# A change to a kernel

A Trainium2 kernel in raw Bass. Each change is traced through the code before it is run; then its result is given, and at the end why.

## The inputs

From the reference program:

~~~python
D_MODEL = 1024
BATCH = 1
SEQ = 512
DEPTH = 2
CHUNK = 64
N_MIXERS = 2
N_RWKV = (DEPTH + 1) // 2
N_MLSTM = DEPTH // 2
EPS = 1e-6
NEG = -1e30
RW_HEAD = 64
RW_HEADS = D_MODEL // RW_HEAD
LORA_W = 64
LORA_A = 64
LORA_G = 160
RW_SEGS = (D_MODEL, LORA_W, D_MODEL, D_MODEL, LORA_A, LORA_G)
RW_IN = sum(RW_SEGS)
GN_EPS = 64e-5
ML_HEADS = 8
ML_QK = D_MODEL // 2 // ML_HEADS
ML_V = D_MODEL // ML_HEADS
ML_QKW = 2 * ML_HEADS * ML_QK
ML_VW = ML_HEADS * ML_V
ML_IN = ML_QKW + 2 * ML_VW + 2 * ML_HEADS
CONV_W = 4
GATE_CAP = 15.0
D_FF = -(-(8 * D_MODEL) // (3 * 256)) * 256
N_RET_LAYERS = (DEPTH + 1) // 2
N_MLA_LAYERS = DEPTH // 2
ROPE_BASE = 10000.0
NORM_EPS = 1e-6
RET_HEADS = 4
RET_QK_DIM = D_MODEL // RET_HEADS
RET_V_DIM = 2 * RET_QK_DIM
RET_WIDTH = RET_HEADS * RET_V_DIM
RET_CHUNK = 128
MLA_HEADS = 16
MLA_NOPE = 128
MLA_ROPE = 64
MLA_V = 128
Q_LORA = 3 * D_MODEL // 4
KV_LORA = D_MODEL // 4
MLA_WIDTH = MLA_HEADS * MLA_V
Q_BLOCK = 128
PLE_DIM = 256
def setup_inputs(seed=0):
    out = dict(first_inputs(seed))
    for name, value in second_inputs(seed + 1).items():
        if name != "x":
            out[name + "_2"] = value
    return out
def setup_inputs(seed=0):
    import zlib
    import numpy as np
    out = dict(_drawn_inputs(seed))
    spreads = {}
    factors = {'rw_w2': 8.0,
     'rw_a0': 7.294,
     'rw_k_k': 6.302,
     'rw_k_a': 4.843,
     'rw_gn_w': 5.672,
     'rw_gn_b': 7.45,
     'ml_conv_b': 8.0,
     'ml_b_i': 23.401,
     'ml_hn_w': 4.421,
     'post_norm_g_2': 2.753,
     'ret_gn_g_2': 3.352,
     'mla_q_norm_g_2': 5.86,
     'mla_kv_norm_g_2': 3.603}
    for name, (base, spread) in spreads.items():
        noise = np.random.default_rng([zlib.crc32(name.encode()), seed]).standard_normal(out[name].shape)
        drawn = base * np.exp(spread * noise) if base else spread * noise
        out[name] = __import__('jax').numpy.asarray(drawn.astype(out[name].dtype))
    for name, factor in factors.items():
        out[name] = (out[name] * factor).astype(out[name].dtype)
    return out
~~~

## The kernel

This version passes the check below. Parts that the changes do not touch are left out, as marked.

~~~python
from contextlib import ExitStack
import numpy as np
import concourse.bass as bass
from concourse import mybir
F32 = mybir.dt.float32
F32R = mybir.dt.float32r
I32 = mybir.dt.int32
ALU = mybir.AluOpType
ACT = mybir.ActivationFunctionType
AX_X = mybir.AxisListType.X
P = 128
T = 512
# ... lines 13 to 21 left out
LORA, LORA_G = 64, 160
# ... lines 23 to 25 left out
MLA_HEADS, NOPE, ROPE, Q_LORA, KV_LORA, PLE = 16, 128, 64, 768, 256, 256
def columns(widths):
    out, at_ = {}, 0
    for name, n in widths:
        out[name] = (at_, at_ + n)
        at_ += n
    return out, at_
# ... lines 33 to 41 left out
        self.sem, self.n = sem, 0
# ... lines 43 to 60 left out
class Chip:
    def __init__(self, nc, ctx, io):
# ... lines 63 to 77 left out
        self.ident = self.keep("ident", [P, P])
# ... lines 79 to 86 left out
        self.bank = [ctx.enter_context(nc.psum_tensor(f"bank{n}", [P, 512], F32)) for n in range(8)]
# ... lines 88 to 117 left out
    def keep(self, name, shape, dt=F32):
        size = 1
        for n in shape[1:]:
            size *= n
        self.names += 1
        t = self.nc.alloc_sbuf_tensor_at(f"{name}_{self.names}", shape, dt, offset=self.top)
        self.top += (size * 4 + 31) // 32 * 32
        assert self.top <= self.limit, (name, self.top)
        return t
# ... lines 127 to 154 left out
    def pe_features(self, pe, b0, u0, n, kt, rhs, before=None, split=None):
        cols = 2 * P
        def split_body(i, s):
# ... lines 158 to 160 left out
            for j in range(2):
                for k in range(kt):
                    if before and s == 0 and j == 0:
                        before(k)
                    mm = three(pe, self.pair(u0 + s)[j][:, :], parts, k, slice(j * P, (j + 1) * P), rhs(k),
# ... lines 166 to 181 left out
    def pe_first(self, pe, b, u, kt, rhs, before, split):
# ... lines 183 to 185 left out
        for k in range(kt):
            before(k)
            for j in range(2):
                mm = three(pe, self.pair(u)[j][:, :], parts, k, slice(j * P, (j + 1) * P), rhs(k),
# ... lines 190 to 192 left out
    def pe_tokens(self, pe, b0, u0, n, kt, lhs, before=None, split=None):
        cols = 2 * P
        def split_body(i, s):
# ... lines 196 to 198 left out
            for j in range(2):
                for half in range(2):
                    tok = slice((2 * j + half) * P, (2 * j + half + 1) * P)
                    out = self.pair(u0 + s)[j][:, half * cols:(half + 1) * cols]
# ... lines 203 to 210 left out
        def body(i, s):
# ... lines 212 to 214 left out
            for j in range(2):
                for half in range(2):
                    for k in range(kt):
                        if before and s == 0 and j == 0 and half == 0:
                            before(k)
                        tok = (2 * j + half) * P
                        mm = pe.matmul(self.pair(u0 + s)[j][:, half * cols:(half + 1) * cols],
# ... lines 222 to 225 left out
    def pe_long(self, pe, b0, u0, tiles, halves, kt, rhs, before=None, split=None):
        per = 2 * halves
        step = 8 // per if per == 4 else 2
        def group(i, r):
            for tile in range(2):
                for half in range(halves):
                    s = r * per + tile * halves + half
# ... lines 233 to 237 left out
                    if tile == 0 and half == 0:
                        self.wait_pair(pe, u0 + r, i) if step == 4 else self.wait_pair2(pe, u0 + r, i)
                    w = self.ring[:, (b0 + s) % SLOTS, 0:kt * P].rearrange("p (k n) -> p k n", k=kt)
                    for k in range(kt):
                        kk = half * kt + k
# ... lines 243 to 245 left out
                        if split:
                            mm = three(pe, self.pair(u0 + r)[tile][:, :], parts, k, slice(0, P), rhs(kk), *ends)
# ... lines 248 to 261 left out
class Split:
    def __init__(self, chip, b0, n, offset=None):
# ... lines 264 to 278 left out
    def low(self, pool, b, i=0, cols=SLOT):
        pool.wait_ge(self.rounded.sem, self.rounded.of(self.place(b)) + 4 * i)
        pool.tensor_tensor(self.c.ring_low[:, b % SLOTS, 0:cols], self.c.ring[:, b % SLOTS, 0:cols],
                           self.high_buf[:, b % 2, 0:cols].bitcast(F32), ALU.subtract).then_inc(self.rest.sem, 1)
    def wait(self, pe, b, i=0):
# ... lines 284 to 287 left out
class Norm:
    def __init__(self, chip, src, dst, tiles, gain, shift=None, bank=4, rstd=None, squares=None,
                 high=None, low=None, rooted=False):
# ... lines 291 to 294 left out
        self.gain, self.shift, self.bank = gain, shift, chip.bank[bank]
# ... lines 296 to 337 left out
    def vector(self, dve, each=None):
# ... lines 339 to 342 left out
        sem = self.scaled[0] if self.shift or self.high else self.normed[0]
        def rest(k):
            dve.wait_ge(self.rounded[0], self.rounded[1] + k + 1)
            high = self.high(k).bitcast(F32)
            if self.shift:
                dve.scalar_tensor_tensor(out=self.low(k), in0=self.dst(k), scalar=self.shift(k), in1=high,
                                         op0=ALU.add, op1=ALU.subtract).then_inc(self.normed[0], 1)
            else:
                dve.tensor_tensor(self.low(k), self.dst(k), high, ALU.subtract).then_inc(self.normed[0], 1)
# ... lines 352 to 363 left out
class Step:
    def __init__(self, chip, name, results, tally=None):
        tally = tally or chip.step_tally()
        self.name, self.sem, self.base = name, tally.sem, tally.take(results)
    def of(self, k):
        return self.base + k + 1
# ... lines 370 to 372 left out
        self.sem = tally.sem
# ... lines 374 to 378 left out
        chip.entries[chip.phase] = self
# ... lines 380 to 387 left out
        chip.tail = self
# ... lines 389 to 436 left out
        chip.entries[chip.phase] = self
# ... lines 438 to 441 left out
class RawTail:
# ... lines 443 to 449 left out
        chip.tail = self
# ... lines 451 to 453 left out
        nxt, S = self.next(), len(self.scales)
# ... lines 455 to 461 left out
    def tile_vector(self, dve, n):
        nxt, S = self.next(), len(self.scales)
        dve.wait_ge(nxt.rounded.sem, nxt.rounded.of(n))
        dve.scalar_tensor_tensor(out=nxt.low(n), in0=self.c.x[:, n, :], scalar=nxt.gain(n),
                                 in1=nxt.high(n).bitcast(F32), op0=ALU.mult, op1=ALU.subtract)\
# ... lines 467 to 475 left out
        S = len(self.scales)
# ... lines 477 to 506 left out
CHUNK = 64
# ... lines 508 to 520 left out
        chip.floor = chip.top
def head_group(n):
    return slice(32 * (n % 4), 32 * (n % 4) + 32)
# ... lines 524 to 527 left out
def spread_heads(chip, pe, out, n, rows):
    g, col = head_group(n), 32 * (n % 4) + 2 * (n // 4)
    for h in range(2):
        mm = pe.matmul(out[h * HEAD:(h + 1) * HEAD, :], chip.ident[g, col + h:col + h + 1].to_broadcast([32, HEAD]),
                       rows[g, :], start=True, stop=True)
    return mm
def rwkv_project(chip):
    chip.limit = SBUF
# ... lines 536 to 587 left out
    def tensor(pe):
# ... lines 589 to 615 left out
        def first(k, n):
            return three(pe, chip.pair(u_r + n // 2)[n % 2][:, :], parts[n // 2], k, slice(n % 2 * P, (n % 2 + 1) * P),
# ... lines 618 to 636 left out
        def head_sums(bank, products, step, half, done):
            for n in range(4 * half, 4 * half + 4):
# ... lines 639 to 652 left out
        for k in range(KD):
            for j, s in enumerate("wa"):
                pe.wait_ge(mixed.sem, mixed.of(order[s] * KD + k))
                half = slice(j * LORA, (j + 1) * LORA)
                mm = pe.matmul(chip.pair(u_wa)[0][half, :], w[:, k, half], raw[s][:, k, :],
# ... lines 658 to 661 left out
        def spread(half):
            for n in range(4 * half, 4 * half + 4):
                if half:
# ... lines 665 to 668 left out
        low_rank_tile(b_g, chip.pair(u_g)[0][:, :], slice(0, P), "g")
        pe.wait_ge(kk_inverse.sem, kk_inverse.of(1))
        spread(0)
        low_rank_tile(b_g, chip.pair(u_g)[1][0:LORA_G - P, :], slice(P, LORA_G), "g")
# ... lines 673 to 676 left out
        for n in range(KD):
            chip.wait_pair(pe, u_l + n)
            for j in ((0, 1) if n < KD - 1 else (1, 0)):
                half = slice(j * LORA, (j + 1) * LORA)
                mm = pe.matmul(chip.pair(u_l + n)[j][:, :], w[half, n * P:(n + 1) * P], low_rank[half, :],
# ... lines 682 to 803 left out
    def vector(dve):
# ... lines 805 to 808 left out
        def scale_pair(i):
            cols = slice(KD + 2 * i, KD + 2 * i + 2)
# ... lines 811 to 817 left out
        def shift_pair(i):
            cols = slice(2 * i, 2 * i + 2)
# ... lines 820 to 829 left out
        def rest(s, k):
            dve.wait_ge(x_rounded.sem, x_rounded.of(rounds[s] * KD + k))
            dve.tensor_tensor(xs_low[s][:, k, :], raw[s][:, k, :], xs_high[s][:, k, :].bitcast(F32), ALU.subtract)\
# ... lines 833 to 868 left out
        for half in range(2):
            for n in range(4 * half, 4 * half + 4):
                rest("v", n)
            for n in range(4 * half, 4 * half + 4):
# ... lines 873 to 882 left out
        for n in range(KD):
# ... lines 884 to 887 left out
            dve.tensor_scalar(product(n), f.kb[:, n, :], 1.0, chip.v("k_a")[:, n:n + 1], ALU.subtract, ALU.mult)\
# ... lines 889 to 897 left out
    def gpsimd(pool):
        for n in range(2):
            pool.wait_ge(first_rounded.sem, first_rounded.of(n))
            pool.tensor_tensor(w_first_low[:, n, :], w_first[:, n, :], w_first_high[:, n, :].bitcast(F32),
                               ALU.subtract).then_inc(first_rest.sem, 1)
# ... lines 903 to 923 left out
    def __init__(self, chip, name, per, pairs=KD):
        self.per = per
        self.step = Step(chip, "ch_" + name, per * pairs)
        self.sem = self.step.sem
    def wait(self, eng, p, k=None):
        eng.wait_ge(self.sem, self.step.of(p * self.per + (self.per - 1 if k is None else k)))
def rwkv_chunks(chip):
# ... lines 931 to 935 left out
    chip.top = chip.x_offset
# ... lines 937 to 939 left out
    chip.top = low_top
# ... lines 941 to 953 left out
    prod_, half = chip.keep("block_product", [64, 512]), chip.keep("block_half", [64, 8, 8])
# ... lines 955 to 961 left out
    s_mm, masked = per("s_mm", 4), per("masked", 4)
# ... lines 963 to 981 left out
    def rows(h):
        return slice(64 * h, 64 * h + 64)
# ... lines 984 to 987 left out
    def chunk(c):
        return slice(c * CHUNK, (c + 1) * CHUNK)
# ... lines 990 to 993 left out
    def tensor(pe):
        pe.wait_ge(cleared.sem, cleared.of(2))
        def scores(p, part):
            for n in range(4):
                c = 4 * part + n
                for h in range(2):
                    mm = pe.matmul(chip.bank[4 + 2 * part + h][:, n * P:(n + 1) * P].rearrange("p (a t) -> p a t", a=2),
                                   bk[rows(h), c, :], f.all[rows(h), 0:5:4, p, chunk(c)], start=True, stop=True)
                    if n == 3:
                        mm.then_inc(s_mm.sem, 1)
# ... lines 1004 to 1012 left out
        def keys(p):
            for c in range(NC_):
                mm = pe.transpose(chip.bank[6 + c // 4][:, (c % 4) * P:(c % 4 + 1) * P], bk[:, c, :], chip.ident[:, :])
                if c % 4 == 3:
                    mm.then_inc(bk_mm.sem, 1)
        def rows_and_values(p):
            for n in range(4):
                mm = pe.transpose(chip.bank[4][:, n * P:(n + 1) * P], f.nkk[:, p, n * P:(n + 1) * P], chip.ident[:, :])
            mm.then_inc(av_mm.sem, 1)
            for n in range(3):
                pe.transpose(chip.bank[5][:, n * P:(n + 1) * P], f.v[:, p, CHUNK + n * P:CHUNK + (n + 1) * P],
                             chip.ident[:, :])
            pe.matmul(chip.bank[5][0:64, 3 * P:], f.v[:, p, chunk(7)], chip.ident[:, :], start=True, stop=True)
            pe.matmul(chip.bank[5][64:P, 3 * P:], f.v[:, p, chunk(0)], chip.ident[:, :], start=True, stop=True)\
# ... lines 1027 to 1243 left out
    def vector(dve):
# ... lines 1245 to 1249 left out
        def key(p):
# ... lines 1251 to 1256 left out
            two = bk[:, :, :].rearrange("p (c a) n -> p c (a n)", a=2).rearrange("p c (a n) -> p c a n", n=CHUNK)
            pairs_of = lambda ap: ap.rearrange("p (c a) n -> p c a n", a=2)
            dve.tensor_tensor(two[:, :, 0:4:3, :], pairs_of(systems(f.kb, p)), pairs_of(en[:, :, :]), ALU.mult)\
               .then_inc(keyed.sem, 1)
            dve.tensor_tensor(two[:, :, 1:3, :], pairs_of(systems(f.k, p)), pairs_of(en[:, :, :]), ALU.mult)\
# ... lines 1262 to 1285 left out
        def solve_corner(p):
# ... lines 1287 to 1291 left out
            dve.tensor_reduce(half[:, :, :], product, AX_X, ALU.add).then_inc(solved.sem, 1)
            solved.wait(dve, p, 15)
            dve.tensor_tensor(product, y_all[:, 0:8, 0:8].unsqueeze(2).to_broadcast([64, 8, 8, 8]),
                              half[:, :, :].rearrange("p k j -> p j k").unsqueeze(1).to_broadcast([64, 8, 8, 8]),
# ... lines 1296 to 1309 left out
        def mask(n):
# ... lines 1311 to 1313 left out
            for part in range(2):
                for h in range(2):
                    s_mm.wait(dve, n, 2 * part + h)
# ... lines 1317 to 1374 left out
    def gpsimd(pool):
# ... lines 1376 to 1391 left out
        for c in range(1, NC_):
            for g in range(2):
                u = 2 * c + g
                here = slice(half_pairs * g, half_pairs * (g + 1))
# ... lines 1396 to 1409 left out
    def sync(sp, phase):
# ... lines 1411 to 1416 left out
        def turn(p):
# ... lines 1418 to 1432 left out
        turn(0)
        for p in range(KD):
# ... lines 1435 to 1452 left out
            if p + 1 < KD:
                turn(p + 1)
# ... lines 1455 to 1460 left out
def rwkv_output(chip):
    chip.limit = SBUF - 8 * SLOT
# ... lines 1463 to 1543 left out
    def gpsimd(pool):
        split.low(pool, b_o)
        split.low(pool, b_o + 1)
        for n in range(KD):
            pool.wait_ge(z_rounded.sem, z_rounded.of(n))
            pool.tensor_tensor(z_low[:, n, :], z[:, n, :], z_high[:, n, :].bitcast(F32), ALU.subtract)\
# ... lines 1550 to 1589 left out
    chip.floor = chip.base_floor
# ... lines 1591 to 1601 left out
def ffn(chip, layer):
# ... lines 1603 to 1665 left out
    def vector(dve):
        def up(i, s):
# ... lines 1668 to 1673 left out
            dve.tensor_tensor(at(hid_low, 4 * i + s), one(prod[:, s % 2, :]),
                              at(hid_high, 4 * i + s).bitcast(F32), ALU.subtract).then_inc(rest.sem, 1)
# ... lines 1676 to 1722 left out
def mlstm(chip):
    m = 48
    H = ML_HEADS
    ST = T // P
# ... lines 1727 to 1745 left out
    rows = chip.keep("gate_rows", [40, 5, T])
# ... lines 1747 to 1766 left out
    dgm, ex = Step(chip, "ml_masked", H), Step(chip, "ml_exp", 7 * H)
    s_mm, wt = Step(chip, "ml_s_mm", 3 * H), Step(chip, "ml_weight", 3 * H)
# ... lines 1769 to 1772 left out
    half, og_ready = Step(chip, "ml_half", 2), Step(chip, "ml_og", H)
    z_mul, z_rounded, z_ready = Step(chip, "ml_z_product", H), Step(chip, "ml_z_rounded", H), Step(chip, "ml_z", H)
    OFF = {0: 4 * P, 2: 7 * P, 1: 8 * P}
    def part(hd):
        return slice(64 * (hd % 2), 64 * (hd % 2) + 64)
    def weight(hd, i, j):
        at_ = i * P if i == j else OFF[i] + (j - i - 1) * P
        return wts[:, hd % 2, at_:at_ + P]
# ... lines 1781 to 1786 left out
    def tensor(pe):
# ... lines 1788 to 1791 left out
        def gate_columns():
            pe.wait_ge(gate_v.sem, gate_v.of(4))
            for n in range(ST):
                mm = pe.matmul(chip.bank[7][:, n * H:(n + 1) * H], ee[:, n * P:(n + 1) * P], chip.ident[0:H, 0:H],
                               start=True, stop=True)
            mm.then_inc(cols_mm.sem, 1)
            for n in range(ST):
                mm = pe.matmul(chip.bank[6][:, n * H:(n + 1) * H], mt[:, n * P:(n + 1) * P], chip.ident[0:H, 0:H],
                               start=True, stop=True)
            mm.then_inc(cols_mm.sem, 1)
        def broadcast(hd):
            if hd >= 2:
                pe.wait_ge(bc_ready.sem, bc_ready.of(hd - 2))
            pe.matmul(chip.bank[4 + hd % 2][:, :], chip.ident[0:H, hd:hd + 1].to_broadcast([H, P]), mm_,
                      start=True, stop=True).then_inc(bc_mm.sem, 1)
        def scores(hd):
# ... lines 1808 to 1814 left out
            mm.then_inc(s_mm.sem, 1)
# ... lines 1816 to 1818 left out
            score(chip.bank[5][:, 3 * P:T], 2, 3 * P).then_inc(s_mm.sem, 1)
            if hd:
                pe.wait_ge(wt.sem, wt.of(3 * (hd - 1) + 2))
            score(chip.bank[6][:, 0:2 * P], 1, 2 * P).then_inc(s_mm.sem, 1)
# ... lines 1823 to 1835 left out
        def turn(hd):
# ... lines 1837 to 1839 left out
            for j in range(ST):
                mm = pe.transpose(turned_bank(hd)[:, j * P:(j + 1) * P], nd[:, j, 0:P], chip.ident[:, :])
            mm.then_inc(t_mm.sem, 1)
        def out_gate(hd):
# ... lines 1844 to 1851 left out
            for k in range(KD):
                mm = three(pe, chip.pair(u)[hd % 2][:, :], split.parts(b, KD, 2 * P), k,
                           slice(hd % 2 * P, (hd % 2 + 1) * P), parts(k), k == 0, k == KD - 1)
            mm.then_inc(chip.gemm_done, 1)
        def out_tile(n, first, last):
            b = b_w + n // 2
            for k in range(first, last):
                if n < 2:
                    pe.wait_ge(z_ready.sem, z_ready.of(k))
                mm = three(pe, chip.pair(u_w + n // 2)[n % 2][:, :], split.parts(b, KD, 2 * P), k,
                           slice(n % 2 * P, (n % 2 + 1) * P), z_parts(k), k == 0, k == KD - 1)
# ... lines 1863 to 1868 left out
        for k in range(KD):
            mm = three(pe, chip.pair(u_g)[0][0:40, :], split.parts(b_g, KD, 2 * P), k, slice(0, 40), parts(k),
# ... lines 1871 to 1887 left out
        for hd in range(H):
# ... lines 1889 to 1893 left out
            if hd:
                turn(hd - 1)
# ... lines 1896 to 1902 left out
        turn(H - 1)
# ... lines 1904 to 1912 left out
    def scalar(act):
# ... lines 1914 to 1951 left out
        def exponentials(hd):
# ... lines 1953 to 1959 left out
            for i in range(ST):
                act.activation(weight(hd, i, i), dg[:, hd % 2, i * P:(i + 1) * P], ACT.Exp,
                               bias=ecol[:, i, hd:hd + 1], scale=-1.0).then_inc(ex.sem, 1)
            for i in (0, 2, 1):
                act.activation(wts[:, hd % 2, OFF[i]:OFF[i] + (ST - 1 - i) * P], m_all[:, hd, (i + 1) * P:T], ACT.Exp,
                               bias=ecol[:, i, hd:hd + 1], scale=-1.0).then_inc(ex.sem, 1)
# ... lines 1966 to 1980 left out
        for hd in range(H):
# ... lines 1982 to 2009 left out
    def vector(dve):
# ... lines 2011 to 2029 left out
        dve.tensor_tensor_scan(lfc, ones_row[32:32 + H, :], lf, 0.0, ALU.mult, ALU.subtract).then_inc(gate_v.sem, 1)
# ... lines 2031 to 2033 left out
        dve.scalar_tensor_tensor(out=ee, in0=li, scalar=GATE_CAP, in1=bsum, op0=ALU.mult, op1=ALU.subtract)\
# ... lines 2035 to 2042 left out
        for hd in range(H):
            dve.wait_ge(bc_mm.sem, bc_mm.of(hd))
            dve.tensor_copy(m_all[:, hd, :], chip.bank[4 + hd % 2][:, :]).then_inc(bc_ready.sem, 1)
        def weigh(hd):
            w = wts[:, hd % 2, :]
            for n, (a, b, bank, done) in enumerate(((0, 4 * P, 4, 3), (4 * P, 8 * P, 5, 5), (8 * P, 10 * P, 6, 6))):
                dve.wait_ge(ex.sem, ex.of(7 * hd + done))
                dve.wait_ge(s_mm.sem, s_mm.of(3 * hd + n))
# ... lines 2051 to 2082 left out
        for hd in range(H):
# ... lines 2084 to 2092 left out
    def gpsimd(pool):
        def mask(hd):
            pool.wait_ge(bc_ready.sem, bc_ready.of(hd))
            if hd >= 2:
                pool.wait_ge(ex.sem, ex.of(7 * (hd - 2) + 3))
# ... lines 2098 to 2101 left out
        def root_of(hd):
# ... lines 2103 to 2108 left out
            if hd == 0:
                pool.wait_ge(half.sem, half.of(0))
            pool.tensor_tensor(root, root, cols[:, 6, :, :], ALU.pow).then_inc(power.sem, 1)
        def gate_of(hd):
            u = u_o + hd // 2
            pool.wait_ge(chip.pair_free[u % 2], 2 * (u // 2) + hd % 2 + 1)
            if hd == 0:
                pool.wait_ge(half.sem, half.of(1))
            pool.tensor_scalar(og[:, hd, :], og[:, hd, :], 1.0, hn[:, hd:hd + 1], ALU.add, ALU.mult)\
                .then_inc(og_ready.sem, 1)
        def rest_z(hd):
            pool.wait_ge(z_rounded.sem, z_rounded.of(hd))
            pool.tensor_tensor(z_low[:, hd, :], og[:, hd, :], z_high[:, hd, :].bitcast(F32), ALU.subtract)\
                .then_inc(z_ready.sem, 1)
        pool.memset(cols[:, 6, :, :], -0.5).then_inc(half.sem, 1)
        pool.tensor_scalar(hn[:, :], chip.v("hn_w"), 0.5, None, ALU.mult).then_inc(half.sem, 1)
# ... lines 2125 to 2130 left out
        for hd in range(H):
# ... lines 2132 to 2154 left out
class Rope:
    def __init__(self, chip, column):
        self.chip, self.column = chip, column
# ... lines 2158 to 2173 left out
    def vector(self, dve):
# ... lines 2175 to 2183 left out
        dve.tensor_scalar(n, n, ROUND, None, ALU.subtract).then_inc(r.sem, 1)
# ... lines 2185 to 2197 left out
        chip.post, self.chip, self.phase = self, chip, chip.phase
    def next(self):
        return self.chip.entries[self.phase + 1]
def retention(chip):
    ST, RH = T // P, RET_HEADS
# ... lines 2203 to 2218 left out
    turn = chip.keep("turned", [P, 4, T])
# ... lines 2220 to 2223 left out
    before = chip.tail
# ... lines 2225 to 2237 left out
    s_mm, wt = Step(chip, "ret_scores", RH * ST), Step(chip, "ret_weight", RH * ST)
# ... lines 2239 to 2243 left out
    def tensor(pe):
        h_parts = entry.parts
        def scores(hd):
            for i in range(ST):
# ... lines 2248 to 2253 left out
                mm.then_inc(s_mm.sem, 1)
# ... lines 2255 to 2274 left out
        for i in range(ST):
            mm = pe.matmul(chip.bank[6][:, i:i + 1], rho[:, i * P:(i + 1) * P], chip.ident[:, 0:1],
# ... lines 2277 to 2295 left out
        for r in range(4):
            chip.wait_pair(pe, u_o + r)
            for tile in range(2):
# ... lines 2299 to 2301 left out
                for n in range(2 * KD):
                    if b == b_o:
                        pe.wait_ge(z_rest.sem, z_rest.of(n))
                    mm = three(pe, chip.pair(u_o + r)[tile][:, :], parts, n, slice(0, P),
# ... lines 2306 to 2361 left out
    def gpsimd(pool):
        for b in range(b_g + 2, b_o + 2):
            split.low(pool, b)
        for n in range(RH * VT):
            pool.wait_ge(z_rounded.sem, z_rounded.of(n))
            pool.tensor_tensor(z_low[:, n, :], z[:, n, :], z_high[:, n, :].bitcast(F32), ALU.subtract)\
# ... lines 2368 to 2371 left out
    def vector(dve):
# ... lines 2373 to 2405 left out
        def rope_pair(pair):
            b, u = pairs[pair]
            for m in range(4):
                n = 4 * pair + m
                x1, x2 = chip.pair(u + m)[0][:, :], chip.pair(u + m)[1][:, :]
# ... lines 2411 to 2414 left out
                for r, (a, f) in enumerate(((x1, rope.cos), (x2, rope.sin), (x2, rope.cos), (x1, rope.sin))):
                    dve.tensor_tensor(turn[:, r, :], a, f[:, :], ALU.mult).then_inc(turned.sem, 1)
                dve.wait_ge(turned.sem, turned.of(4 * n + 3))
                dve.sem_inc(chip.pair_free[(u + m) % 2], 2)
                for a, op in enumerate((ALU.subtract, ALU.add)):
                    dve.tensor_tensor(dst[:, 2 * (m % 2) + a, :], turn[:, 2 * a, :], turn[:, 2 * a + 1, :], op)\
                       .then_inc(roped.sem, 1)
        def weights(hd):
            for i in range(ST):
                n = hd * ST + i
                dve.wait_ge(s_mm.sem, s_mm.of(n))
# ... lines 2426 to 2430 left out
        def finish(hd):
# ... lines 2432 to 2434 left out
            for j in range(VT):
                n = hd * VT + j
                dve.scalar_tensor_tensor(out=turn[:, j, :], in0=chip.bank[4 + j][:, :],
# ... lines 2438 to 2440 left out
                dve.tensor_tensor(z[:, n, :], z[:, n, :], turn[:, j, :], ALU.mult).then_inc(z_ready.sem, 1)
# ... lines 2442 to 2453 left out
class PleEntry:
# ... lines 2455 to 2470 left out
        chip.entries[chip.phase] = self
        split.prefetched = split.swapped = True
    def tensor(self, pe):
        chip = self.c
# ... lines 2475 to 2494 left out
        chip, a = self.c, self.a
# ... lines 2496 to 2532 left out
    def vector(self, dve):
# ... lines 2534 to 2544 left out
            dve.tensor_tensor(x[:, k, :], x[:, k, :], y[:, k, :], ALU.add).then_inc(self.x_ready.sem, 1)
        def low(k):
            dve.wait_ge(self.rounded.sem, self.rounded.of(k))
            dve.tensor_tensor(self.x_low[:, k, :], x[:, k, :], self.x_high[:, k, :].bitcast(F32), ALU.subtract)\
               .then_inc(self.rest.sem, 1)
        for k in range(KD):
            dve.wait_ge(self.y_ready.sem, self.y_ready.of(k))
            dve.tensor_tensor(y[:, k, :], y[:, k, :], self.rstd[:, :], ALU.mult).then_inc(self.scaled.sem, 1)
            add(k)
            if k:
                low(k - 1)
        low(KD - 1)
    def gpsimd(self, pool):
        self.split.low(pool, self.b_g + 1)
        self.split.low(pool, self.b_g)
    def wait(self, pe, k):
        pe.wait_ge(self.rest.sem, self.rest.of(k))
def ple(chip, layer):
    chip.top += 4 * KD * T
    x_high, x_low = (chip.keep("x_" + n, [P, KD, T], F32R) for n in ("high", "low"))
    sig = chip.keep("ple_gate", [P, 2, T])
    tail_offset = chip.top
    chip.top = chip.base_floor + 4 * 6 * KD * T
    pp = chip.keep("ple_proj", [P, KD, T])
    b_p, u_p = chip.take_blocks(1), chip.take_groups(4)
    b_g, u_g = chip.take_blocks(4), chip.take_groups(4)
    split = Split(chip, b_g, 4)
    entry = PleEntry(chip, layer, chip.top, split, b_p, u_p, b_g, x_high, x_low, pp)
    gate = Step(chip, "ple_gate", KD)
    prod, added = Step(chip, "ple_product", KD), Step(chip, "ple_added", KD)
    if layer == 0:
        tail = RawTail(chip, tail_offset, lambda eng, n: eng.wait_ge(added.sem, added.of(n)), (lambda n: 1.0,))
    else:
        tail, chip.out_ready = None, added
    def tensor(pe):
        def parts(k):
            return x_high[:, k, :], x_low[:, k, :]
        chip.pe_first(pe, b_g, u_g, KD, parts, lambda k: entry.wait(pe, k), split)
        chip.pe_features(pe, b_g + 1, u_g + 1, 3, KD, parts, split=split)
    def scalar(act):
        for n in range(KD):
            chip.wait_tile(act, b_g + n // 2, n % 2)
            if n >= 2:
                act.wait_ge(prod.sem, prod.of(n - 2))
            u = u_g + n // 2
            act.activation(sig[:, n % 2, :], chip.pair(u)[n % 2][:, :], ACT.Sigmoid).then_inc(gate.sem, 1)
            act.wait_ge(gate.sem, gate.of(n))
            act.sem_inc(chip.pair_free[u % 2], 1)
            if n in (1, 3):
                split.high(act, b_g + n // 2 + 2)
            if tail and n == 5:
                tail.next().split.high(act, tail.next().b0)
            if tail and n < KD - 1:
                tail.tile_scalar(act, n)
        if tail:
            tail.scalar(act)
    def gpsimd(pool):
        split.low(pool, b_g + 2)
        split.low(pool, b_g + 3)
        if tail:
            tail.gpsimd(pool)
    def vector(dve):
        for n in range(KD):
            dve.wait_ge(gate.sem, gate.of(n))
            dve.wait_ge(entry.copied.sem, entry.copied.of(n))
            dve.tensor_tensor(pp[:, n, :], pp[:, n, :], sig[:, n % 2, :], ALU.mult).then_inc(prod.sem, 1)
            dve.wait_ge(prod.sem, prod.of(n))
            dve.tensor_tensor(chip.x[:, n, :], chip.x[:, n, :], pp[:, n, :], ALU.add).then_inc(added.sem, 1)
            if tail:
                tail.tile_vector(dve, n)
    return tensor, scalar, vector, gpsimd
def mla(chip):
    ST, H = T // P, MLA_HEADS
    SCALE = float(NOPE + ROPE) ** -0.5
    QT, CT = Q_LORA // P, KV_LORA // P
    h_offset = chip.top
    qn, kn = chip.keep("q_nope", [P, 4, T]), chip.keep("k_nope", [P, 4, T])
    h_low, y = (chip.over(n, [P, KD, T], dt, h_offset) for n, dt in (("h_low", F32R), ("y", F32)))
    c_offset = chip.top
    c, c_high = chip.keep("latents", [P, QT + CT, T]), chip.keep("latents_high", [P, QT + CT, T], F32R)
# ... lines 2625 to 2631 stand in the diff
    z_offset = chip.top
    z = chip.keep("z", [P, H, T])
    z_low = chip.over("z_low", [P, H, T], F32R, z_offset)
    rope = Rope(chip, 1)
    turn_offset = chip.top
    turn = chip.keep("turned", [P, 4, T])
    o = chip.over("o", [P, 4, T], F32, turn_offset)
    probs_offset = chip.top
    pr = chip.keep("probs", [P, ST, T])
    pt = chip.keep("probs_t", [P, ST, T])
    h_high = chip.over("h_high", [P, KD, T], F32R, probs_offset)
    small = chip.keep("softmax_cols", [P, 2, 4 * ST])
    rho, rstd = chip.keep("rho", [P, T]), chip.keep("rstd", [P, T])
    before = chip.tail
    q_norm = Norm(chip, lambda n: c[:, n, :], lambda n: c[:, n, :], QT,
                  lambda n: chip.v("q_g")[:, n:n + 1], squares=lambda n: c_sq[:, n, :], rstd=rstd,
                  high=lambda n: c_high[:, n, :], low=lambda n: c_low[:, n, :])
    kv_norm = Norm(chip, lambda n: c[:, QT + n, :], lambda n: c[:, QT + n, :], CT,
                   lambda n: chip.v("kv_g")[:, n:n + 1], squares=lambda n: c_sq[:, QT + n, :], rstd=rope.ang,
                   bank=5, high=lambda n: c_high[:, QT + n, :], low=lambda n: c_low[:, QT + n, :])
    b_c, u_c = chip.take_blocks(4), chip.take_groups(4)
    b_r, u_r = chip.take_blocks(1), chip.take_groups(1)
    b_g, u_g = chip.take_blocks(8), chip.take_groups(8)
    quarters = [(chip.take_blocks(4), chip.take_groups(7)) for _ in range(4)]
    b_o, u_o = chip.take_blocks(8), chip.take_groups(4)
    split = Split(chip, b_c, b_o + 8 - b_c)
    entry = RawEntry(chip, split, b_c, lambda n: chip.v("pre_g")[:, KD + n:KD + n + 1], lambda n: h_high[:, n, :],
                     lambda n: h_low[:, n, :])
# ... lines 2660 to 2668 stand in the diff
    masked, top, negated = (Step(chip, "mla_" + n, H * ST) for n in ("masked", "max", "neg_max"))
    ex, inv, soft = (Step(chip, "mla_" + n, H * ST) for n in ("exp", "inverse", "softmax"))
    t_mm, t_copy = Step(chip, "mla_t_mm", H * ST), Step(chip, "mla_t_copy", H * ST)
    o_mm, o_copy = Step(chip, "mla_o_mm", H), Step(chip, "mla_o_copy", H)
    silu, z_ready = Step(chip, "mla_silu", H), Step(chip, "mla_z", H)
    z_rounded, z_rest = Step(chip, "mla_z_rounded", H), Step(chip, "mla_z_rest", H)
    post = Post(chip, y, split, b_o, u_o)
    def latent_parts(n):
        return c_high[:, n, :], c_low[:, n, :]
    def tensor(pe):
        h_parts = entry.parts
        chip.pe_first(pe, b_c, u_c, KD, h_parts, lambda n: entry.wait(pe, n), split)
        before.sums(pe, 4)
        chip.pe_features(pe, b_c + 1, u_c + 1, 3, KD, h_parts, split=split)
        chip.pe_features(pe, b_r, u_r, 1, KD, h_parts, split=split)
        chip.pe_features(pe, b_g, u_g, 4, KD, h_parts, split=split)
        q_norm.tensor(pe)
        kv_norm.tensor(pe)
        chip.pe_features(pe, b_g + 4, u_g + 4, 4, KD, h_parts, split=split)
        q_norm.wait(pe, QT - 1)
        kv_norm.wait(pe, CT - 1)
        for qt in range(4):
            b, u = quarters[qt]
            chip.pe_features(pe, b, u, 3, QT, latent_parts, split=split)
            split.wait(pe, b + 3)
            w_high, w_low = split.parts(b + 3, CT, 8 * P)
            for n in range(8):
                g = u + 3 + n // 2
                if n % 2 == 0:
                    chip.wait_pair(pe, g)
                out = chip.pair(g)[n % 2]
                for k in range(CT):
                    if n < 4:
                        mm = three(pe, out[:, :], (w_high, w_low), k, slice(n * P, (n + 1) * P),
                                   latent_parts(QT + k), k == 0, k == CT - 1)
                    else:
                        w_v = [a[:, k, 4 * P:8 * P] for a in (w_high, w_low)]
                        mm = three(pe, out[:, :], (c_high, c_low), QT + k, slice((n - 4) * P, (n - 3) * P),
                                   w_v, k == 0, k == CT - 1)
                if n < 7:
# ... lines 2709 to 2726 stand in the diff
                    if n >= 2:
                        pe.wait_ge(t_copy.sem, t_copy.of(n - 2))
# ... lines 2729 to 2736 stand in the diff
                for i in range(ST):
                    pe.wait_ge(t_copy.sem, t_copy.of(hd * ST + i))
                    mm = pe.matmul(chip.bank[2 + hd % 2][:, i * P:T], v[:, i, (hd % 4) * P:(hd % 4 + 1) * P],
                                   pt[:, i, i * P:T], start=(i == 0), stop=(i == ST - 1))
                mm.then_inc(o_mm.sem, 1)
            scores(4 * qt)
            for a in range(4):
                if a < 3:
                    scores(4 * qt + a + 1)
                values(4 * qt + a)
            pe.wait_ge(o_copy.sem, o_copy.of(4 * qt + 3))
        for r in range(4):
            for tile in range(2):
                split.wait(pe, b_o + 2 * r + tile)
                if tile == 0:
                    chip.wait_pair(pe, u_o + r)
                parts = split.parts(b_o + 2 * r + tile, H, P)
                for n in range(H):
                    if r == 0 and tile == 0:
                        pe.wait_ge(z_rest.sem, z_rest.of(n))
                    mm = three(pe, chip.pair(u_o + r)[tile][:, :], parts, n, slice(0, P),
                               (z_high[:, n, :], z_low[:, n, :]), n == 0, n == H - 1)
                mm.then_inc(chip.gemm_done, 2)
        post.next().tensor(pe)
    def scalar(act):
        rope.load(act)
        rope.scalar(act)
        act.wait_ge(before.mean.sem, before.mean.of(0))
        act.activation(rho[:, :], chip.bank[4][:, :], ACT.Sqrt, bias=chip.eps[:, :], scale=1.0 / D)\
           .then_inc(in_root.sem, 1)
        for n in range(4):
            split.high(act, b_c + n + 2)
        q_norm.square(act, ready=lambda n: act.wait_ge(lat.sem, lat.of(n)))
        kv_norm.square(act, ready=lambda n: act.wait_ge(lat.sem, lat.of(QT + n)))
        split.high(act, b_g + 1)
        def gate(n):
            if n % 2:
                split.high(act, b_g + n // 2 + 2, cols=SLOT if n < H - 4 else QT * 2 * P)
            act.wait_ge(gated.sem, gated.of(n))
            act.activation(z[:, n, :], z[:, n, :], ACT.Silu).then_inc(silu.sem, 1)
        for n in range(8):
            gate(n)
        q_norm.root_and_round(act, each=lambda k: gate(8 + k))
        kv_norm.root_and_round(act)
        gate(14)
        gate(15)
        for qt in range(4):
            b, u = quarters[qt]
            if qt:
                act.wait_ge(o_mm.sem, o_mm.of(4 * qt - 1))
            for n in range(4):
                g = u + n // 2
                chip.wait_tile(act, b + n // 2, n % 2)
                act.activation(qn[:, n, :], chip.pair(g)[n % 2][:, :], ACT.Copy).then_inc(raised.sem, 1)
                act.wait_ge(raised.sem, raised.of(12 * qt + n))
                act.sem_inc(chip.pair_free[g % 2], 1)
                if n % 2:
                    split.high(act, b + n // 2 + 2, cols=QT * 2 * P if n == 1 else SLOT)
            for n in range(8):
                g = u + 3 + n // 2
                if n < 7:
                    act.wait_ge(up_mm.sem, up_mm.of(7 * qt + n))
                else:
                    act.wait_ge(chip.gemm_done, 2 * (b + 3) + 2)
                dst = kn[:, n, :] if n < 4 else v[:, n - 4, :]
                act.activation(dst, chip.pair(g)[n % 2][:, :], ACT.Copy).then_inc(raised.sem, 1)
                act.wait_ge(raised.sem, raised.of(12 * qt + 4 + n))
                act.sem_inc(chip.pair_free[g % 2], 1)
            for n in range(2):
                split.high(act, b + 4 + n, cols=QT * 2 * P if qt < 3 else SLOT)
            for a in range(5):
                if a < 4:
                    hd = 4 * qt + a
                    for j in range(ST):
                        n = hd * ST + j
                        act.wait_ge(negated.sem, negated.of(n))
                        if hd:
                            act.wait_ge(t_mm.sem, t_mm.of(hd * ST - 1))
                        w = (j + 1) * P
                        act.activation(pr[:, j, 0:w], chip.bank[4 + j][:, 0:w], ACT.Exp,
                                       bias=small[:, 0, 4 * (hd % 4) + j:4 * (hd % 4) + j + 1], scale=SCALE,
                                       accum_out=small[:, 1, 4 * (hd % 4) + j:4 * (hd % 4) + j + 1])\
                           .then_inc(ex.sem, 1)
                    for i in range(ST):
                        n = hd * ST + i
                        act.wait_ge(t_mm.sem, t_mm.of(n))
                        if hd:
                            act.wait_ge(o_mm.sem, o_mm.of(hd - 1))
                        act.activation(pt[:, i, i * P:T], chip.bank[i % 2][:, i * P:T], ACT.Copy)\
                           .then_inc(t_copy.sem, 1)
                if a:
                    hd = 4 * qt + a - 1
                    act.wait_ge(o_mm.sem, o_mm.of(hd))
                    act.activation(o[:, hd % 4, :], chip.bank[2 + hd % 2][:, :], ACT.Copy).then_inc(o_copy.sem, 1)
        for n in range(H):
            act.wait_ge(z_ready.sem, z_ready.of(n))
            act.activation(z_high[:, n, :], z[:, n, :], ACT.Copy).then_inc(z_rounded.sem, 1)
        post.next().scalar(act)
    def vector(dve):
        rope.vector(dve)
        rope.wait(dve)
        dve.wait_ge(in_root.sem, in_root.of(0))
        dve.reciprocal(rho[:, :], rho[:, :]).then_inc(inverse.sem, 1)
        dve.wait_ge(inverse.sem, inverse.of(0))
        for n in range(QT + CT):
            u = u_c + n // 2
            chip.wait_tile(dve, b_c + n // 2, n % 2)
            dve.tensor_tensor(c[:, n, :], chip.pair(u)[n % 2][:, :], rho[:, :], ALU.mult).then_inc(lat.sem, 1)
            dve.wait_ge(lat.sem, lat.of(n))
            dve.sem_inc(chip.pair_free[u % 2], 1)
# ... lines 2847 to 2853 stand in the diff
            dve.wait_ge(turned.sem, turned.of(4 * n + 3))
        chip.wait_tile(dve, b_r, 1)
# ... lines 2856 to 2866 stand in the diff
            chip.wait_tile(dve, b_g + n // 2, n % 2)
            dve.tensor_tensor(z[:, n, :], chip.pair(u)[n % 2][:, :], rho[:, :], ALU.mult).then_inc(gated.sem, 1)
            dve.wait_ge(gated.sem, gated.of(n))
            dve.sem_inc(chip.pair_free[u % 2], 1)
        for n in range(8):
            gate(n)
        q_norm.vector(dve, each=lambda k: gate(8 + k))
        kv_norm.vector(dve)
        gate(14)
        gate(15)
# ... lines 2877 to 2883 stand in the diff
            dve.sem_inc(chip.pair_free[(u + 2) % 2], 2)
# ... lines 2885 to 2894 stand in the diff
                    col = 4 * (hd % 4) + j
                    w = (j + 1) * P
                    s = chip.bank[4 + j]
                    dve.wait_ge(s_mm.sem, s_mm.of(n))
                    dve.tensor_tensor(s[:, j * P:w], s[:, j * P:w], chip.k("later"), ALU.add)\
                       .then_inc(masked.sem, 1)
                    dve.wait_ge(masked.sem, masked.of(n))
                    dve.reduce_max(small[:, 0, col:col + 1], s[:, 0:w], AX_X).then_inc(top.sem, 1)
                    dve.wait_ge(top.sem, top.of(n))
                    dve.tensor_scalar(small[:, 0, col:col + 1], small[:, 0, col:col + 1], -SCALE, None, ALU.mult)\
                       .then_inc(negated.sem, 1)
            def normalise(hd):
                for j in range(ST):
                    n = hd * ST + j
                    col = 4 * (hd % 4) + j
                    w = (j + 1) * P
                    s1 = small[:, 1, col:col + 1]
                    dve.wait_ge(ex.sem, ex.of(n))
                    dve.reciprocal(s1, s1).then_inc(inv.sem, 1)
                    dve.wait_ge(inv.sem, inv.of(n))
                    dve.tensor_scalar(pr[:, j, 0:w], pr[:, j, 0:w], s1, None, ALU.mult).then_inc(soft.sem, 1)
            for a in range(4):
                maxima(4 * qt + a)
                normalise(4 * qt + a)
        for n in range(H):
            dve.wait_ge(z_rounded.sem, z_rounded.of(n))
            dve.tensor_tensor(z_low[:, n, :], z[:, n, :], z_high[:, n, :].bitcast(F32), ALU.subtract)\
               .then_inc(z_rest.sem, 1)
        post.next().vector(dve)
    def gpsimd(pool):
        for b in range(b_c + 2, quarters[0][0]):
            split.low(pool, b)
        for n in range(2):
            split.low(pool, quarters[0][0] + n, cols=QT * 2 * P)
        for qt in range(4):
            b = quarters[qt][0]
            split.low(pool, b + 2, cols=QT * 2 * P)
            split.low(pool, b + 3)
            for n in range(2):
                split.low(pool, b + 4 + n, cols=QT * 2 * P if qt < 3 else SLOT)
            for hd in range(4 * qt, 4 * qt + 4):
                pool.wait_ge(o_copy.sem, o_copy.of(hd))
                pool.tensor_tensor(z[:, hd, :], z[:, hd, :], o[:, hd % 4, :], ALU.mult).then_inc(z_ready.sem, 1)
        for b in range(b_o + 2, b_o + 8):
            split.low(pool, b)
        post.next().gpsimd(pool)
    return tensor, scalar, vector, gpsimd
def block_trunk(nc, io, phases):
    with ExitStack() as ctx:
        chip = Chip(nc, ctx, io)
        const_ready = chip.sem("const_ready")
        phase_done, out_done = chip.phase_done, chip.sem("out_done")
        programs, syncs = [], []
        for phase in phases:
            chip.begin_phase()
            first = chip.blocks
            program = phase(chip)
            programs.append(program[:4])
            syncs.append((range(first, chip.blocks), program[4] if len(program) > 4 else None))
        n_blocks = chip.blocks
        assert n_blocks == io["stream"].shape[0], (n_blocks, io["stream"].shape)
        def between(eng, n):
            if n:
                eng.wait_ge(phase_done, 4 * n)
            else:
                eng.wait_ge(const_ready, CONSTS)
        block = ctx.enter_context(nc.Block())
        @block.sync
        def _(sp):
            for n, (blocks, sync) in enumerate(syncs):
                if sync:
                    sync(sp, n)
                else:
                    for b in blocks:
                        chip.load(sp, b)
            for k in range(KD):
                sp.wait_ge(chip.out_ready.sem, chip.out_ready.of(k))
                sp.dma_start(io["y"][k * P:(k + 1) * P, :], chip.x[:, k, :]).then_inc(out_done, 16)
            sp.wait_ge(phase_done, 4 * len(programs))
            sp.wait_ge(out_done, 16 * KD)
# ... lines 2975 to 3000 left out
        def _(pool):
            pool.memset(chip.ident[:, :], 0.0).then_inc(const_ready, 1)
            pool.wait_ge(const_ready, CONSTS - 1)
            pool.affine_select(out=chip.ident[:, :], in_=chip.ident[:, :], compare_op=ALU.not_equal, fill=1.0,
# ... lines 3005 to 3058 left out
def stream_mla(i):
# ... lines 3060 to 3063 left out
    out = [weight_blocks(w[:, :c], KD, 2 * P), weight_blocks(rope_w, KD, 2 * P),
           weight_blocks(w[:, c + ROPE:], KD, 2 * P)]
    uq = i["mla_w_uq_2"][0].reshape(Q_LORA, MLA_HEADS, NOPE + ROPE)
# ... lines 3067 to 3155 left out
~~~

## The check

Each version is built for the chip and then run in the instruction-level simulator with its race detector on. The run must end, and the outputs must be finite and agree with the reference within bounds. A version can fail by a data race, a semaphore race, a deadlock, NaN or inf, wrong values, a read of memory that it has not written, or a refusal by the build. The simulator fills memory that was never written with NaN and refuses most reads of bytes that still belong to an earlier tile.

## Change 1, to the kernel above

~~~diff
--- before.py
+++ after.py
@@ -2625,7 +2625,7 @@
     c_low = chip.over("latents_low", [P, QT + CT, T], F32R, c_offset)
     c_sq = chip.over("latents_squared", [P, QT + CT, T], F32, c_offset + 4 * (QT + CT) * T)
     z_high = chip.over("z_high", [P, H, T], F32R, c_offset)
-    kz, qr = chip.keep("k_rope", [P, 2, T]), chip.keep("q_rope", [P, 2, T])
+    kr, qr = chip.keep("k_rope", [P, 2, T])[:, 0, :], chip.keep("q_rope", [P, 4, T // 2])
     v_offset = chip.top
     v = chip.keep("v_tok", [P, ST, 4 * P])
     scaled_trig = chip.over("scaled_trig", [P, 2, T], F32, v_offset)
@@ -2660,9 +2660,9 @@
     in_root, inverse, trig = Step(chip, "mla_in_root", 1), Step(chip, "mla_in_inverse", 1), Step(chip, "mla_trig", 2)
     gated = Step(chip, "mla_gated", H)
     lat = Step(chip, "mla_latent", QT + CT)
-    zeroed, k_rope = Step(chip, "mla_zeroed", 1), Step(chip, "mla_k_rope", 4)
+    k_rope = Step(chip, "mla_k_rope", 4)
     turned = Step(chip, "mla_turned", 4 * 5)
-    q_rope = Step(chip, "mla_q_rope", 8 * 4)
+    q_rope = Step(chip, "mla_q_rope", 16 * 4)
     raised = Step(chip, "mla_raised", 4 * 12)
     up_mm = Step(chip, "mla_up_mm", 4 * 7)
     s_mm = Step(chip, "mla_scores", H * ST)
@@ -2709,18 +2709,20 @@
                     mm.then_inc(up_mm.sem, 1)
             mm.then_inc(chip.gemm_done, 2)
             pe.wait_ge(raised.sem, raised.of(12 * qt + 11))
-            pe.wait_ge(q_rope.sem, q_rope.of(8 * qt + 7))
+            pe.wait_ge(q_rope.sem, q_rope.of(16 * qt + 15))
             pe.wait_ge(k_rope.sem, k_rope.of(3))
             def scores(hd):
                 a = hd % 4
-                for j in range(ST):
-                    n = hd * ST + j
-                    if hd:
-                        pe.wait_ge(ex.sem, ex.of(n - ST))
-                    out = chip.bank[4 + j][:, 0:(j + 1) * P]
-                    pe.matmul(out, qn[:, a, j * P:(j + 1) * P], kn[:, a, 0:(j + 1) * P], start=True, stop=False)
-                    pe.matmul(out, qr[:, a // 2, j * P:(j + 1) * P], kz[:, a % 2, 0:(j + 1) * P],
-                              start=False, stop=True).then_inc(s_mm.sem, 1)
+                for two in range(ST // 2):
+                    for j in (2 * two, 2 * two + 1):
+                        if hd:
+                            pe.wait_ge(ex.sem, ex.of((hd - 1) * ST + j))
+                        pe.matmul(chip.bank[4 + j][:, 0:(j + 1) * P], qn[:, a, j * P:(j + 1) * P],
+                                  kn[:, a, 0:(j + 1) * P], start=True, stop=False)
+                    for j in (2 * two, 2 * two + 1):
+                        half = slice(j % 2 * ROPE, (j % 2 + 1) * ROPE)
+                        pe.matmul(chip.bank[4 + j][:, 0:(j + 1) * P], qr[half, a, two * P:(two + 1) * P],
+                                  kr[half, 0:(j + 1) * P], start=False, stop=True).then_inc(s_mm.sem, 1)
             def values(hd):
                 for i in range(ST):
                     n = hd * ST + i
@@ -2729,8 +2731,8 @@
                     for j in range(i, ST):
                         if i == 0:
                             pe.wait_ge(soft.sem, soft.of(hd * ST + j))
-                        mm = pe.matmul(chip.bank[i % 2][:, j * P:(j + 1) * P], pr[:, j, i * P:(i + 1) * P],
-                                       chip.ident[:, :], start=True, stop=True)
+                        mm = pe.transpose(chip.bank[i % 2][:, j * P:(j + 1) * P], pr[:, j, i * P:(i + 1) * P],
+                                          chip.ident[:, :])
                     mm.then_inc(t_mm.sem, 1)
                 if hd >= 2:
                     pe.wait_ge(o_copy.sem, o_copy.of(hd - 2))
@@ -2847,7 +2849,6 @@
             if n == 4:
                 for j, f in enumerate((rope.cos, rope.sin)):
                     dve.tensor_tensor(scaled_trig[:, j, :], f[:, :], rho[:, :], ALU.mult).then_inc(trig.sem, 1)
-        dve.memset(kz[:, :, :], 0.0).then_inc(zeroed.sem, 1)
         def turn_pair(n, x1, x2, cos=rope.cos[:, :], sin=rope.sin[:, :]):
             for m, (a, b) in enumerate(((x1, cos), (x2, sin), (x2, cos), (x1, sin))):
                 dve.tensor_tensor(turn[:, m, :], a[:, :], b, ALU.mult).then_inc(turned.sem, 1)
@@ -2856,11 +2857,10 @@
         dve.wait_ge(trig.sem, trig.of(1))
         turn_pair(0, *chip.pair(u_r), scaled_trig[:, 0, :], scaled_trig[:, 1, :])
         dve.sem_inc(chip.pair_free[u_r % 2], 2)
-        dve.wait_ge(zeroed.sem, zeroed.of(0))
         for g in range(4):
             rows = slice(32 * g, 32 * g + 32)
             a = 2 * (g % 2)
-            dve.tensor_tensor(kz[rows, g // 2, :], turn[rows, a, :], turn[rows, a + 1, :],
+            dve.tensor_tensor(kr[rows, :], turn[rows, a, :], turn[rows, a + 1, :],
                               ALU.add if g % 2 else ALU.subtract).then_inc(k_rope.sem, 1)
         def gate(n):
             u = u_g + n // 2
@@ -2877,7 +2877,7 @@
         for qt in range(4):
             b, u = quarters[qt]
             chip.wait_tile(dve, b + 2, 1)
-            dve.wait_ge(k_rope.sem, k_rope.of(3)) if qt == 0 else dve.wait_ge(q_rope.sem, q_rope.of(8 * qt - 1))
+            dve.wait_ge(k_rope.sem, k_rope.of(3)) if qt == 0 else dve.wait_ge(q_rope.sem, q_rope.of(16 * qt - 1))
             if qt:
                 dve.wait_ge(z_ready.sem, z_ready.of(4 * qt - 1))
             turn_pair(qt + 1, *chip.pair(u + 2))
@@ -2885,10 +2885,12 @@
             for g in range(4):
                 rows = slice(32 * g, 32 * g + 32)
                 for half in range(2):
-                    at_ = 64 * (g % 2) + 32 * half
-                    dve.tensor_tensor(qr[at_:at_ + 32, g // 2, :], turn[rows, 2 * half, :],
-                                      turn[rows, 2 * half + 1, :], ALU.add if half else ALU.subtract)\
-                       .then_inc(q_rope.sem, 1)
+                    x1, x2 = (turn[rows, 2 * half + m, :].rearrange("p (a r t) -> p a r t", r=2, t=P) for m in range(2))
+                    for r in range(2):
+                        at_ = ROPE * r + 32 * half
+                        dve.tensor_tensor(qr[at_:at_ + 32, g, :].rearrange("p (a t) -> p a t", t=P),
+                                          x1[:, :, r, :], x2[:, :, r, :], ALU.add if half else ALU.subtract)\
+                           .then_inc(q_rope.sem, 1)
             def maxima(hd):
                 for j in range(ST):
                     n = hd * ST + j
~~~

### Trace

1. Hunks in order.
   - Allocation: `kz` [P,2,T] becomes `kr`, the slice `[:, 0, :]` of a [P,2,T] tile. `qr` goes from [P,2,T] to [P,4,T//2].
   - Steps: `zeroed` is dropped and `q_rope` grows from 32 to 64 results.
   - `tensor`: the `q_rope` wait index changes. `scores` runs in pairs of j, with 64-row rope matmuls into banks 4 to 7.
   - `values`: a matmul against `ident` becomes `pe.transpose`, into banks 0 and 1.
   - `vector`: the `kz` memset is removed.
   - `vector`: the wait on `zeroed` is removed, and the key rope now writes `kr[rows, :]`.
   - `vector`: the wait between quarters becomes `16 * qt - 1`.
   - `vector`: the query rope writes 16 pieces per quarter into `qr`.

2. Space. `qr` was 2·512·4 = 4096 bytes per partition and is now 4·256·4 = 4096. The tile behind `kr` is still 4096. `v_offset` and everything after it stay put, so no overlay moves. Slot 1 of the `kr` tile is unused.

3. Removed memset and wait. Are any bytes of `kr` read that only the memset wrote? The key loop writes `rows = slice(32 * g, 32 * g + 32)` for g = 0..3: partitions 0–31, 32–63, 64–95 and 96–127, each over all 512 columns. That covers the whole of `kr`. The removed wait ordered only the memset against these writes, on the same engine, and that writer is gone. PE still holds `pe.wait_ge(k_rope.sem, k_rope.of(3))` before `scores`, and four increments are still made.

4. Values in `kr`. Formerly `kz[rows, g // 2, :]` put g = 0, 1 in rows 0–63 of slot 0 and g = 2, 3 in rows 64–127 of slot 1. `kz[:, a % 2]` was contracted against heads held in either half, so each half already was a full rotated key. The operands and signs are unchanged: g even subtracts `turn` 0 and 1, g odd adds `turn` 2 and 3. `kr` therefore holds the key twice, once per half.

5. Query layout. `turn[rows, 2 * half + m, :]` is viewed as "p (a r t)" with r = 2, t = 128, so a = 2, and the token is 256a + 128r + t. Piece r goes to partitions 64r + 32·half, head g, column 128a + t.
   - First trip, g=0, half=0, r=0: tokens 0–127 and 256–383 go to partitions 0–31, columns 0–255.
   - Middle, g=2, half=0, r=1: tokens 128–255 and 384–511 go to partitions 64–95.
   - Last, g=3, half=1, r=1: partitions 96–127.

   The reader takes `qr[half, a, two * P:(two + 1) * P]` with half from j % 2. For j = 3 that is partitions 64–127, columns 128–255, tokens 384–511, which is block 3. For j = 0, 1 and 2 the blocks match likewise. Within a half, rows 0–31 hold the subtracted part and 32–63 the added part, the same order as in `kr`. All 128 × 4 × 256 elements are written before the first read.

6. Legality of those DVE instructions. Both SBUF inputs start at partition 32g, the same quadrant, so the two-input hang rule for VectorE in the Trainium skill is not met. The later dimensions step inside a row: inputs [32,2,128] with step 256, output [32,2,128] contiguous. Shapes agree. The generator feeding `x1, x2` is consumed at once by the unpacking, so `half` and `rows` are current.

7. Counts for `q_rope`. One quarter gives 4·2·2 = 16, and four give 64 = `16 * 4`. PE waits `q_rope.of(16 * qt + 15)`, the last of the quarter: 15, 31, 47, 63. DVE waits `q_rope.of(16 * qt - 1)` for qt ≥ 1, the last of the quarter before, ahead of overwriting `turn`. Removing `zeroed` may shift which tally a later step takes; the body of `step_tally` is left out.

8. Reuse of `qr` and `turn`. Can quarter 1 overwrite `qr` while PE reads it? DVE first waits `z_ready.of(4 * qt - 1)`, which needs `o_copy` of head 3, which needs `o_mm` of head 3. That matmul follows `scores(3)` on PE, and the Trainium skill's TensorE page says matmuls start and complete in program order. The overwrite is ordered. `o` lies over `turn`; ACT writes `o` only after an `o_mm`, hence after PE's full `q_rope` wait for that quarter.

9. PSUM groups in `scores`. For two = 0 the order is: bank 4 start (K=128), bank 5 start, bank 4 rope from rows 0–63, bank 5 rope from rows 64–127. Two groups are open at once. Does one `start=True` clear the other's bits? Clearing reaches only the bank written, and the banks differ. For two = 1 the same holds for banks 6 and 7. The adjacent rope matmuls use different row tiles and may overlap, but they target different banks, so the row-tile collision rule is not met. Operand starts 0 and 64 agree between `qr` and `kr`. Output width is at most 512 fp32.

10. Ordering with readers. `s_mm` is incremented in the order j = 0, 1, 2, 3, so `s_mm.of(n)` still means row block j. DVE touches bank 4+j only after the final matmul there. For the next head, PE waits `ex.of((hd - 1) * ST + j)`, equal to the old n − ST, before writing bank 4+j. Does waiting for j = 1 before the rope of j = 0 form a cycle? `ex` of head hd−1 needs `negated` of hd−1 and `t_mm.of((hd-1) * ST - 1)` from `values(hd - 2)`, which PE issues before `scores(hd)`. Example: `scores(2)` needs `ex` of head 1, which needs `t_mm` of `values(0)`, issued earlier. No cycle appears.

11. `pe.transpose`. `in` is fp32 `pr` [128,128], the identity is fp32 and the output fp32, the same form as `turn(hd)` in `mlstm`. The result equals `pr` transposed, as the matmul gave. Nothing accumulates in banks 0 and 1 there, so cleared bits harm nothing. The pair-packing rule concerns 1- and 2-byte elements. Waits on `soft` and `t_copy` are kept, and `mm.then_inc` still marks the last transpose.

12. Weighing. No fault was found. The riskiest new access is the half-row read of `qr` against `kr` in two interleaved groups; it is closed by `half = slice(j % 2 * ROPE, (j % 2 + 1) * ROPE)` matching `at_ = ROPE * r + 32 * half`, and by the separate banks `4 + j`. The unseen tally assignment leaves a small doubt. The forecast is a pass.

Verdict before the run: it passes the check (chance of passing: 90 in 100).

### Result

The version passed the check. It also gave the right result on a Trainium2 chip.

## Why change 1 passed

A near version failed with a data race:

~~~text
RaceCondition: Single-core race (core 0)
WRITE(ple_proj_140_188) without proper synchronization with prior op READ(h_high_171_219) which is PE instruction #9316, but this WRITE is only synchronized with PE instructions through #9312.
Prior Instruction I-9124 :  PE Matmult out=[dt.float32@bank3_set:[[512, 128], [1, 512]]] in=[dt.float32r@h_high_171_219_set:[[4096, 128], [1, 512]], dt.float32r@w_high_14_62_set+128:[[4096, 128], [1, 128]]] start_tensor_calc=True stop_tensor_calc=False tile_size=(128, 128) tile_position=(0, 0) 
[cut]
~~~

From that version to this one:

~~~diff
--- before.py
+++ after.py
@@ -2626,5 +2626,5 @@
     c_sq = chip.over("latents_squared", [P, QT + CT, T], F32, c_offset + 4 * (QT + CT) * T)
     z_high = chip.over("z_high", [P, H, T], F32R, c_offset)
-    kr, qr = chip.keep("k_rope", [P, T]), chip.keep("q_rope", [P, 4, T // 2])
+    kr, qr = chip.keep("k_rope", [P, 2, T])[:, 0, :], chip.keep("q_rope", [P, 4, T // 2])
     v_offset = chip.top
     v = chip.keep("v_tok", [P, ST, 4 * P])
~~~

The change could most easily have broken in memory placement, not in the rope arithmetic. `chip.keep("k_rope", [P, 2, T])[:, 0, :]` still reserves 2·512·4 = 4096 bytes per partition, though only slot 0 is used. So `probs_offset`, where `h_high` lies, does not move.

The near version reserved `[P, T]`, 2048 bytes. Everything allocated after it, `h_high` included, then slid down 2048 bytes, the size of one [P, T] tile. The message shows `h_high` then sharing bytes with `ple_proj`, which `ple` pins at `chip.base_floor + 4 * 6 * KD * T`; likely its last tile met tile 0 of `h_high`.

The two are live together because in the `ple` loop `nxt.high(n)` is already written (`tile_vector` reads it there) while later tiles of `pp` are still in use. The message's read has `start_tensor_calc=True` and bank3: likely `pe_first` of `mla` at k = 0, j = 1. The write, ordered only through PE #9312, is likely the product into `pp[:, n, :]` for a late n, ordered behind the gate matmuls; #9316 lies just past them. The deciding rule, disjoint bytes or an order, comes from the message. `base_floor`, `h_offset` and the tiles of `Rope` are not printed, so the exact overlap is inferred. The near version on a chip: not run.

The trace in hindsight. The forecast was right. Step 2 decided it: "`v_offset` and everything after it stay put, so no overlay moves", with 4096 bytes kept for each of the two tiles; recounted, both hold. It did not ask which live tile of the earlier `ple` phase a shift would meet, and step 12 named the half-row matmuls as the riskiest access instead.

The recounts agree: 16 `q_rope` results per quarter and 64 in all, tokens 384–511 for j = 3, and no wait cycle in `scores(2)`. Step 7 left the body of `step_tally` open; the pass settles that for this run. The chip's right result agrees with steps 6, 9 and 11 on operands, banks and transpose.

To carry over. When a tile in a stacked layout is shrunk or reshaped, check whether later tiles move, and whether any then shares bytes with a fixed-offset tile of a neighbouring phase that is still in use; unused padding may be what keeps them apart.
